# A change to a kernel

A Trainium2 kernel in Tile. Each change is traced through the code before it is run; then its result is given, and at the end why.

## The inputs

From the reference program:

~~~python
D_MODEL = 1024
BATCH = 1
SEQ = 1024
DEPTH = 1
CHUNK = 64
Q_BLOCK = 128
SB_HEAD_DIM = 64
SB_HEADS = D_MODEL // 128
SB_WIDTH = SB_HEADS * SB_HEAD_DIM
SSM_WIDTH = D_MODEL // 2
SSM_GROUP = 16
SSM_GROUPS = SSM_WIDTH // SSM_GROUP
SSM_STATE = 64
N_MEM = 256
XA_HEADS = 4
XA_HEAD_DIM = D_MODEL // XA_HEADS
D_FF = 11 * D_MODEL // 4
CONV_WIDTH = 3
RMS_EPS = 1e-6
IN_WIDTH = 3 * SB_WIDTH + SSM_WIDTH + 2 * D_MODEL
kernel_name = "hybrid_stickbreak_s5_memxattn_convffn"
_drawn_inputs = setup_inputs
def setup_inputs(seed: int = 0) -> dict:
    key = jax.random.key(seed)
    ks = jax.random.split(key, 32)
    L, D, G, P, C = DEPTH, D_MODEL, SSM_GROUPS, SSM_STATE, SSM_GROUP
    gain = lambda k: 1.0 + _normal(k, (L, D), 0.05)
    return {
        "x": _normal(ks[0], (BATCH, SEQ, D), 1.0),
        "mem": _normal(ks[1], (BATCH, N_MEM, D), 1.0),
        "norm_mix_pre": gain(ks[2]),
        "norm_mix_post": gain(ks[3]),
        "w_in": _normal(ks[4], (L, D, IN_WIDTH), D ** -0.5),
        "b_gate": _normal(ks[5], (L, 2 * D), 0.01),
        "ssm_a_re": -0.5 + _normal(ks[6], (L, G, P), 0.01),
        "ssm_a_im": jnp.pi * jnp.arange(P, dtype=jnp.float32)[None, None, :] + _normal(ks[7], (L, G, P), 0.01),
        "ssm_log_dt": jax.random.uniform(ks[8], (L, G), jnp.float32, math.log(1e-3), math.log(1e-1)),
        "ssm_b_re": _normal(ks[9], (L, G, P, C), (2 * C) ** -0.5),
        "ssm_b_im": _normal(ks[10], (L, G, P, C), (2 * C) ** -0.5),
        "ssm_c_re": _normal(ks[11], (L, G, C, P), (2 * P) ** -0.5),
        "ssm_c_im": _normal(ks[12], (L, G, C, P), (2 * P) ** -0.5),
        "ssm_d": _normal(ks[13], (L, SSM_WIDTH), 1.0),
        "ssm_w_glu": _normal(ks[14], (L, SSM_WIDTH, SSM_WIDTH), SSM_WIDTH ** -0.5),
        "ssm_b_glu": _normal(ks[15], (L, SSM_WIDTH), 0.01),
        "w_branch_attn": _normal(ks[16], (L, SB_WIDTH, D), SB_WIDTH ** -0.5),
        "w_branch_ssm": _normal(ks[17], (L, SSM_WIDTH, D), SSM_WIDTH ** -0.5),
        "w_out": _normal(ks[18], (L, D, D), D ** -0.5),
        "norm_xa_pre": gain(ks[19]),
        "norm_xa_post": gain(ks[20]),
        "norm_mem": gain(ks[21]),
        "xa_wq": _normal(ks[22], (L, D, D), D ** -0.5),
        "xa_wk": _normal(ks[23], (L, D, D), D ** -0.5),
        "xa_wv": _normal(ks[24], (L, D, D), D ** -0.5),
        "xa_wo": _normal(ks[25], (L, D, D), D ** -0.5),
        "norm_ffn_pre": gain(ks[26]),
        "norm_ffn_post": gain(ks[27]),
        "ffn_w_up": _normal(ks[28], (L, D, 2 * D_FF), D ** -0.5),
        "ffn_conv_w": _normal(ks[29], (L, CONV_WIDTH, 2 * D_FF), CONV_WIDTH ** -0.5),
        "ffn_conv_b": _normal(ks[30], (L, 2 * D_FF), 0.01),
        "ffn_w_down": _normal(ks[31], (L, D_FF, D), D_FF ** -0.5),
    }
def setup_inputs(seed=0):
    import zlib
    import numpy as np
    out = dict(_drawn_inputs(seed))
    spreads = {}
    factors = {'b_gate': 8.0,
     'ssm_a_re': 64.0,
     'ssm_b_re': 3.708,
     'ssm_b_im': 3.676,
     'ssm_c_re': 3.647,
     'ssm_c_im': 3.682,
     'ssm_b_glu': 33.472,
     'ffn_conv_b': 7.978}
    for name, (base, spread) in spreads.items():
        noise = np.random.default_rng([zlib.crc32(name.encode()), seed]).standard_normal(out[name].shape)
        drawn = base * np.exp(spread * noise) if base else spread * noise
        out[name] = __import__('jax').numpy.asarray(drawn.astype(out[name].dtype))
    for name, factor in factors.items():
        out[name] = (out[name] * factor).astype(out[name].dtype)
    return out
~~~

## The kernel

This version passes the check below. Parts that the changes do not touch are left out, as marked.

~~~python
import math
from contextlib import ExitStack, contextmanager
import concourse.bass as bass
import concourse.tile as tile
from concourse import mybir
from concourse.masks import make_identity
from concourse._compat import with_exitstack
F32 = mybir.dt.float32
F32R = mybir.dt.float32r
BF16 = mybir.dt.bfloat16
AF = mybir.ActivationFunctionType
ALU = mybir.AluOpType
# ... lines 13 to 15 left out
P = 128
S = 1024
D = 1024
KT = D // P
# ... lines 20 to 36 left out
def kernel_body(ctx: ExitStack, tc: tile.TileContext, a: dict, out: bass.AP, dbg=None):
    nc = tc.nc
    V, G, C, T = nc.vector, nc.gpsimd, nc.scalar, nc.tensor
    dma = nc.sync.dma_start
    const = ctx.enter_context(tc.tile_pool(name="const", bufs=1, side="left"))
    wpool = ctx.enter_context(tc.tile_pool(name="wpool", bufs=6, side="left"))
    dpool = ctx.enter_context(tc.tile_pool(name="dpool", bufs=1, space=DRAM))
    ha = ctx.enter_context(tc.tile_pool(name="ha", bufs=4, side="left"))
# ... lines 45 to 50 left out
    x1_d = dpool.tile([KT, P, D], F32, name="x1_d")
    x2_d = dpool.tile([KT, P, D], F32, name="x2_d")
# ... lines 53 to 72 left out
    def banks(**tags):
        outer = dict(psum)
        with tc.tile_pool(name="ps_" + "_".join(tags), bufs=1, space=PSUM, reuse_waits="tile") as pool:
# ... lines 76 to 80 left out
    def ps(tag):
        pool, w, n = psum[tag]
        return pool.tile([P, w], F32, tag=tag, name="ps_" + tag, bufs=n)
# ... lines 84 to 96 left out
    def f(ap):
        return ap.bitcast(F32)
    def wload(src, n=1024, lo=None):
        ws = wpool.tile([P, 1024], F32, tag="ws", name="ws", bufs=WS)
        wl = wpool.tile([P, 1024], F32R, tag="w", name="wl")
        wh = wpool.tile([P, 1024], F32R, tag="w", name="wh")
        dma(ws[:, :n], src)
        C.copy(wh[:, :n], ws[:, :n])
        if lo == "dma":
            C.mul(wl[:, :n], ws[:, :n], -1.0)
            G.dma_start(wl[:, :n], src, accum_op=ALU.add)
            return wh, wl
        (lo or V).tensor_tensor(wl[:, :n], ws[:, :n], f(wh[:, :n]), op=ALU.subtract)
        return wh, wl
    def mm3(acc, sh, sl, mh, ml, first, last):
        T.matmul(acc, sh, mh, start=first, stop=False)
        T.matmul(acc, sh, ml, start=False, stop=False)
        T.matmul(acc, sl, mh, start=False, stop=last)
    def split(dh, dl, src, lo=None):
        C.copy(dh, src)
        (lo or V).tensor_tensor(dl, src, f(dh), op=ALU.subtract)
    def projT_steps(acc, w, nk, hsl):
        wh, wl = w
# ... lines 120 to 123 left out
    def projT(acc, w, nk, hsl):
        drain(projT_steps(acc, w, nk, hsl))
    def projN_steps(acc, chunks, stat, lo=None, order=None, have=None):
        have = {} if have is None else have
        order = order or range(len(chunks))
        for c in order:
            if c not in have:
                have[c] = wload(chunks[c], lo=lo)
            wh, wl = have[c]
            for k2 in range(2):
                k = 2 * c + k2
                for i in range(len(acc)):
                    sh, sl = stat(i, k)
# ... lines 137 to 139 left out
    def projN(acc, chunks, stat, lo=None):
        for _ in projN_steps(acc, chunks, stat, lo):
# ... lines 142 to 146 left out
        def __call__(self, slots=1):
# ... lines 148 to 151 left out
    def pump(steps, n=1):
        for _ in range(n):
            next(steps, None)
    def drain(steps):
        for _ in steps:
            pass
    def rstd_of(pool, ss, two=False):
        r = pool.tile([P, 1], F32, tag="rstd", name="rstd", bufs=3)
        if two:
            V.tensor_tensor(r, ss[:, 0:1], ss[:, 1:2], op=ALU.add)
            V.tensor_scalar(r, r, 1.0 / D, EPS, op0=ALU.mult, op1=ALU.add)
        else:
            V.tensor_scalar(r, ss[:, 0:1], 1.0 / D, EPS, op0=ALU.mult, op1=ALU.add)
        o = pool.tile([P, 1], F32, tag="rstd2", name="rstd2", bufs=3)
        G.tensor_tensor(o, r, mhalf, op=ALU.pow)
        return o
    def norm_rows(pool, xt, xn, gain):
        ss = pool.tile([P, 2], F32, tag="ss", name="ss", bufs=3)
        C.activation(xn, xt, AF.Square, accum_out=ss[:, 0:1])
        r = rstd_of(pool, ss)
        V.scalar_tensor_tensor(xn, xt, r, gain, op0=ALU.mult, op1=ALU.mult)
    def rows_T(tag, xn, put):
        for kk in range(2):
            tp = ps(tag)
            for k in range(4):
                T.transpose(tp[:, k * P:(k + 1) * P], xn[:, (4 * kk + k) * P:(4 * kk + k + 1) * P], ident)
            put(kk, tp.rearrange("p (k t) -> p k t", k=4))
# ... lines 179 to 185 left out
    hT = [[ha.tile([P, 4, S], F32R, tag="ha", name=f"hT{j}{kk}") for kk in range(2)] for j in range(2)]
# ... lines 187 to 191 left out
    ra.enter_context(banks(m=(512, 4), f=(512, 4)))
    pa = ra.enter_context(tc.tile_pool(name="pa", bufs=1, side="right"))
    r0 = ExitStack()
    p0 = r0.enter_context(tc.tile_pool(name="p0", bufs=1, side="right", reuse_waits="tile"))
    gpre = p0.tile([P, D], F32, name="gpre")
    dma(gpre, a["g_mix_pre"].partition_broadcast(P))
    for t in range(KT):
        xt = p0.tile([P, D], F32, tag="xt", name="xt", bufs=4)
        dma(xt, a["x"][t * P:(t + 1) * P, :])
        xn = p0.tile([P, D], F32, tag="xn", name="xn", bufs=2)
# ... lines 202 to 204 left out
    def v_quad(qd, lo=None):
        acc = four("f")
# ... lines 207 to 213 left out
    drain(v_quad(0))
    def gate_early(gi, pool, tag, bufs, lo=G):
# ... lines 216 to 225 left out
        acc = projN(four("mf"[uh]), [a["w_in_N"][1, c] for c in range(4)],
                    lambda i, k: (h_hi(k, slice(4 * uh + i, S, 8)), h_lo(k, slice(4 * uh + i, S, 8))))
# ... lines 228 to 233 left out
    pq = rp.enter_context(tc.tile_pool(name="pq", bufs=1, side="right", reuse_waits="tile"))
# ... lines 235 to 248 left out
    dt, xr, xr8, mag = s32("dt"), s32("xr"), s32("xr8"), s32("mag")
    rho = pa.tile([P, 32], F32, name="rho")
    G.tensor_tensor(dt, ec, ldt, op=ALU.pow)
    V.tensor_tensor(xr, a_re, dt, op=ALU.mult)
    V.tensor_scalar(xr8, xr, 8.0, None, op0=ALU.mult)
    G.tensor_tensor(mag, ec, xr, op=ALU.pow)
    G.tensor_tensor(rho, ec, xr8, op=ALU.pow)
# ... lines 256 to 261 left out
    V.tensor_scalar(nq, nq, MAGIC, None, op0=ALU.add)
# ... lines 263 to 279 left out
    for n in (1, 2, 4):
        sh = [P, 32, n]
# ... lines 282 to 292 left out
    V.tensor_tensor(den, a_re, a_re, op=ALU.mult)
    V.tensor_tensor(t32, a_im, a_im, op=ALU.mult)
    V.tensor_tensor(den, den, t32, op=ALU.add)
    V.reciprocal(inv, den)
    V.tensor_tensor(cr, nr, a_re, op=ALU.mult)
    V.tensor_tensor(t32, ni, a_im, op=ALU.mult)
    V.tensor_tensor(cr, cr, t32, op=ALU.add)
    V.tensor_tensor(cr, cr, inv, op=ALU.mult)
    V.tensor_tensor(ci, ni, a_re, op=ALU.mult)
    V.tensor_tensor(t32, nr, a_im, op=ALU.mult)
    V.tensor_tensor(ci, ci, t32, op=ALU.subtract)
    V.tensor_tensor(ci, ci, inv, op=ALU.mult)
# ... lines 305 to 310 left out
    tx = pq.tile(gc, F32, tag="tmp", name="tx", bufs=2)
    tx2 = pq.tile(gc, F32, tag="tmp", name="tx2", bufs=2)
    crb, cib = bc(cr, 2, gc), bc(ci, 2, gc)
    V.tensor_scalar(tx2, b2, sg, None, op0=ALU.mult)
    V.tensor_tensor(X, b1, crb, op=ALU.mult)
    V.tensor_tensor(tx, tx2, cib, op=ALU.mult)
    V.tensor_tensor(X, X, tx, op=ALU.add)
    V.tensor_tensor(Xs, tx2, crb, op=ALU.mult)
    V.tensor_tensor(tx, b1, cib, op=ALU.mult)
    V.tensor_tensor(Xs, Xs, tx, op=ALU.subtract)
# ... lines 321 to 330 left out
    pb = rs.enter_context(tc.tile_pool(name="pb", bufs=1, side="right"))
    octets = {}
    def ssm_setup(o):
# ... lines 334 to 338 left out
        tb = pb.tile([P, 8, 64], F32, tag="tb", name="tb")
        tb2 = pb.tile([P, 8, 64], F32, tag="tb2", name="tb2")
        for k in range(7):
            n = 1 << k
            sh = [P, 8, n]
# ... lines 344 to 354 left out
        for q in range(2):
            gs = slice(g0 + 4 * q, g0 + 4 * q + 4)
            sh = [P, 4, 8, 16]
# ... lines 358 to 374 left out
    def ssm_front(o, q, fill):
# ... lines 376 to 378 left out
        sh = [P, 4, 8, 16]
# ... lines 380 to 394 left out
        V.tensor_tensor(F1, prb, y1b, op=ALU.mult)
        G.tensor_tensor(tq1, pib, y2b, op=ALU.mult)
        V.tensor_tensor(F1, F1, tq1, op=ALU.add)
        V.tensor_tensor(F2, prb, y2b, op=ALU.mult)
        G.tensor_tensor(tq2, pib, y1b, op=ALU.mult)
        G.tensor_tensor(F2, F2, tq2, op=ALU.subtract)
# ... lines 401 to 419 left out
        G.tensor_tensor(bp, bp, bt, op=ALU.add)
# ... lines 421 to 452 left out
        yield from v_quad(1, lo=V)
        for gi in EARLY_SSM:
            yield from gate_early(gi, pa, "vt", 1, lo=V)
    steps = ssm_fill()
# ... lines 457 to 465 left out
    drain(steps)
    rs.close()
    rg = ExitStack()
    pg = rg.enter_context(tc.tile_pool(name="pg", bufs=1, side="right", reuse_waits="tile"))
# ... lines 470 to 486 left out
    rb.enter_context(banks(z=(512, 3), w=(512, 2), o=(512, 1), f=(512, 2)))
    pat = rb.enter_context(tc.tile_pool(name="pat", bufs=2, side="right", reuse_waits="tile"))
    qk, vo, half = {}, {}, [None]
    def qk_proj(pp):
        Q = [pat.tile([P, S], F32R, tag=f"q{i}", name=f"q{i}") for i in range(2)]
        K = [pat.tile([P, S], F32R, tag=f"k{i}", name=f"k{i}") for i in range(2)]
        kl = [pat.tile([P, S], F32R, tag=f"kl{i}", name=f"kl{i}") for i in range(2)]
        qk[pp] = Q, K, kl
        for idx, hi, scale in ((4 + pp, K, 1.0), (pp, Q, 0.125)):
            w = wload(a["w_in_T"][idx])
            for h in range(2):
# ... lines 498 to 501 left out
                for i in range(2):
                    ln, xl = slice(64 * i, 64 * i + 64), slice(64 - 64 * i, 128 - 64 * i)
                    lo = kl[i][:, sl] if hi is K else ql
# ... lines 505 to 512 left out
    def att_values(pp):
# ... lines 514 to 516 left out
        for hd in range(2):
            vv = pat.tile([P, KT, P], F32R, tag="vv", name="vv")
            m_, x_ = slice(64 * hd, 64 * hd + 64), slice(64 - 64 * hd, 128 - 64 * hd)
            src = v32[:, :, 64 * hd:64 * hd + 64]
# ... lines 521 to 524 left out
    def att_weights(pp, hd, c, fill):
        Q, K, kl = qk[pp]
        ww = []
        for qi in (2 * c, 2 * c + 1):
            nk = (qi + 1) * P
            qs = slice(qi * P, (qi + 1) * P)
# ... lines 531 to 548 left out
    def att_apply(pp, hd, c, ww, fill):
        vv = vo[pp][hd]
        lanes = slice(64 * hd, 64 * hd + 64)
        xl = slice(64 - 64 * hd, 128 - 64 * hd)
        o_ps = ps("o")
        pend_w = []
        def weigh(kp, wth, wtl):
            for kt in (2 * kp, 2 * kp + 1):
                q0 = P if kt == 2 * c + 1 else 0
                for wt in (wth, wtl):
                    T.matmul(o_ps[:, q0:256], vv[:, kt], wt[:, (kt % 2) * 256 + q0:(kt % 2) * 256 + 256],
                             start=(kt == 0 and wt is wth), stop=(kt == 2 * c + 1 and wt is wtl),
                             skip_group_check=True)
        for kp in range(c + 1):
            w_ps = ps("w")
# ... lines 564 to 570 left out
            for sl in ((slice(0, 512),) if kp < c else (slice(0, 256), slice(384, 512))):
                split(wth[:, sl], wtl[:, sl], w_ps[:, sl])
            fill()
            if kp > 0:
                weigh(kp - 1, *pend_w.pop(0))
            pend_w.append((wth, wtl))
        fill()
        weigh(c, *pend_w.pop(0))
# ... lines 579 to 581 left out
        cs_ = slice((c % 2) * 256, (c % 2 + 1) * 256)
        C.copy(oT[lanes, cs_], o_ps[lanes, 0:256])
        V.tensor_copy(ox[xl, cs_], o_ps[xl, 0:256])
        if c % 2:
            dma(ox[lanes, :], ox[xl, :])
            G.tensor_tensor(oT[lanes, :], oT[lanes, :], ox[lanes, :], op=ALU.add)
            dma(oa_d[pp][lanes, (c // 2) * 512:(c // 2 + 1) * 512], oT[lanes, :])
    def att_fill(pp):
        if pp < 3:
            yield from qk_proj(pp + 1)
        for gi in EARLY_ATT[pp]:
            yield from gate_early(gi, pat, "glog", 2)
    steps = qk_proj(0)
    pend = []
    for pp in range(4):
        drain(steps)
        steps = att_fill(pp)
        fill = Fill(steps, 32 * (pp < 3) + 16 * len(EARLY_ATT[pp]), 52)
        att_values(pp)
        for n in range(8):
            pend.append((pp, n // 4, n % 4, att_weights(pp, n // 4, n % 4, fill)))
            if len(pend) == 2:
                att_apply(*pend.pop(0), fill)
    att_apply(*pend.pop(0), fill)
    drain(steps)
    rb.close()
    rm = ExitStack()
    rm.enter_context(banks(f=(512, 6), t=(512, 2)))
    pm = rm.enter_context(tc.tile_pool(name="pm", bufs=1, side="right", reuse_waits="tile"))
    mg = [pm.tile([P, S], F32, name=f"mg{i}") for i in range(KT)]
    rc_ = ExitStack()
    pc = rc_.enter_context(tc.tile_pool(name="pc", bufs=2, side="right", reuse_waits="tile"))
    gates, branch = {}, {}
    early = EARLY_SSM + sum(EARLY_ATT, ())
    def gate(br, d):
# ... lines 617 to 622 left out
        w = wload(a["w_in_T"][8 + gi])
        gates[br, d] = gt = pc.tile([P, S], F32, tag="gt", name="gt", bufs=3)
        for h in range(2):
            sl = slice(h * 512, (h + 1) * 512)
            acc = ps("f")
            projT(acc, w, KT, lambda k: (h_hi(k, sl), h_lo(k, sl)))
            C.activation(gt[:, sl], acc, AF.Sigmoid, bias=bgate[:, gi:gi + 1])
    def branch_in(br):
        oh, ol = [], []
        for i in range(4):
# ... lines 633 to 636 left out
            split(th, tl, o32)
# ... lines 638 to 640 left out
    def merge(br, d):
        oh, ol = branch[br]
        w = wload(a[("w_bs_T", "w_ba_T")[br]][d], 512)
        gt = gates[br, d]
        for h in range(2):
            sl = slice(h * 512, (h + 1) * 512)
            acc = ps("f")
# ... lines 648 to 650 left out
            else:
                V.tensor_tensor(gt[:, sl], acc, gt[:, sl], op=ALU.mult)
                G.tensor_tensor(mg[d][:, sl], mg[d][:, sl], gt[:, sl], op=ALU.add)
    memT = pc.tile([P, 2, KT, 256], F32R, name="memT", bufs=1)
    def mem_norm():
        gme = gain_row(pc, "g_mem")
        for t in range(2):
            xt = pc.tile([P, D], F32, tag="o32", name="xm")
            dma(xt, a["mem"][t * P:(t + 1) * P, :])
            xn = pc.tile([P, D], F32, tag="o32", name="xmn")
            norm_T(pc, "t", xt, xn, gme,
                   lambda kk: (memT[:, 0, 4 * kk:4 * kk + 4, t * P:(t + 1) * P],
                               memT[:, 1, 4 * kk:4 * kk + 4, t * P:(t + 1) * P]))
    def mem_k(m):
        w = wload(a["xa_wk_T"][m])
        acc = ps("t")[:, :256]
        projT(acc, w, KT, lambda k: (memT[:, 0, k, :], memT[:, 1, k, :]))
        kt32 = pc.tile([P, 512], F32, tag="kv", name="kt32")
        C.copy(kt32[:, :256], acc)
        dma(mk_d[:, m, :], kt32[:, :256])
    def mem_v(dh):
        acc = [ps("t"), ps("t")]
        for _ in projN_steps(acc, [a["xa_wv_N"][dh, c] for c in range(4)],
                             lambda i, k: (memT[:, 0, k, i * P:(i + 1) * P], memT[:, 1, k, i * P:(i + 1) * P])):
            yield
        for i in range(2):
            v32 = pc.tile([P, 512], F32, tag="kv", name="mv32")
            C.copy(v32, acc[i])
            dma(mv_d[:, i, dh * 512:(dh + 1) * 512], v32)
# ... lines 680 to 683 left out
    for br in range(2):
        for d in range(KT):
            if d + 2 < KT:
                gate(br, d + 2)
            elif br == 0:
                gate(1, d + 2 - KT)
# ... lines 690 to 692 left out
            else:
                if d % 4 == 0:
                    vs = mem_v(d // 4)
                pump(vs, 4 if d % 4 < 3 else 99)
# ... lines 697 to 699 left out
    hb = ctx.enter_context(tc.tile_pool(name="hb", bufs=4, side="left", reuse_waits="tile"))
    mT = []
    for h in range(2):
        mh = hb.tile([P, KT, 512], F32R, tag="hb", name=f"mh{h}")
        ml = hb.tile([P, KT, 512], F32R, tag="hb", name=f"ml{h}")
        for d in range(KT):
            split(mh[:, d], ml[:, d], mg[d][:, h * 512:(h + 1) * 512])
        mT.append((mh, ml))
    rm.close()
    rps = ExitStack()
    rps.enter_context(banks(m=(512, 6), t=(512, 2)))
    class OutProj:
        def __init__(self, pool, h, oT_, wname, xres, gpost, gpre, xout, put):
            self.__dict__.update(locals())
            self.xn = {}
            self.ys = [pool.tile([P, D], F32, tag="y", name="y", bufs=4) for _ in range(4)]
            self.ss = [pool.tile([P, 2], F32, tag="ss2", name="ss2", bufs=8) for _ in range(4)]
        def steps(self, dh, acc, tiles=range(4), lo=G, order=None, have=None):
            tiles = list(tiles)
            yield from projN_steps(acc, [a[self.wname][dh, c] for c in range(4)],
                                   lambda i, k: (self.oT_[0][:, k, tiles[i] * P:(tiles[i] + 1) * P],
                                                 self.oT_[1][:, k, tiles[i] * P:(tiles[i] + 1) * P]),
                                   lo=lo, order=order, have=have)
            for n, i in enumerate(tiles):
                ysl = self.ys[i][:, dh * 512:(dh + 1) * 512]
                C.activation(ysl, acc[n], AF.Square, accum_out=self.ss[i][:, dh:dh + 1])
                V.tensor_tensor(ysl, acc[n], self.gpost[:, dh * 512:(dh + 1) * 512], op=ALU.mult)
        def mm(self, dh, acc, tiles=range(4), lo=G):
            drain(self.steps(dh, acc, tiles, lo))
        tag, xr, turns, xbufs = "t", "xn", range(4), 2
        def rows(self, i):
            pool, y = self.pool, self.ys[i]
            t = 4 * self.h + i
            xr = pool.tile([P, D], F32, tag=self.xr, name="xr", bufs=self.xbufs)
            dma(xr, self.xres(t))
            r = rstd_of(pool, self.ss[i], two=True)
            V.scalar_tensor_tensor(y, y, r, xr, op0=ALU.mult, op1=ALU.add)
            dma(self.xout(t), y)
            self.xn[i] = xr if self.xr == "xn" else pool.tile([P, D], F32, tag="xn", name="xn", bufs=2)
            norm_rows(pool, y, self.xn[i], self.gpre)
        def turn(self, i):
            rows_T(self.tag, self.xn.pop(i), lambda kk, tp: self.put(i, kk, tp))
        def finish(self):
            for n in range(5):
                if n < 4:
                    self.rows(self.turns[n])
                    yield
                if n > 0:
                    self.turn(self.turns[n - 1])
                    yield
    r5 = ExitStack()
    p5 = r5.enter_context(tc.tile_pool(name="p5", bufs=1, side="right", reuse_waits="tile"))
    gmp = gain_row(p5, "g_mix_post")
    gxp = gain_row(p5, "g_xa_pre")
    h2 = [tuple(ha.tile([P, KT, 512], F32R, tag="ha", name=f"h2{n}{h}") for n in "hl") for h in range(2)]
    def mix_out(h):
        def put(i, kk, tp):
            split(*(d[:, 4 * kk:4 * kk + 4, i * P:(i + 1) * P] for d in h2[h]), tp)
        return OutProj(p5, h, mT[h], "w_out_N", lambda t: a["x"][t * P:(t + 1) * P, :], gmp, gxp,
                       lambda t: x1_d[t], put)
    m0 = mix_out(0)
    m0.mm(0, four("m"))
    m0.mm(1, four("m"))
    m1 = mix_out(1)
    m0.xr = m1.xr = "xr"
    mk = hb.tile([P, 2, KT, 256], F32R, tag="hb", name="mk")
    mv = hb.tile([P, 2, 2, D], F32R, tag="hb", name="mv")
    def mem_load():
        for dst, src in ((mk, mk_d), (mv, mv_d)):
            d3 = dst.rearrange("p s a b -> p s (a b)")
            s2_ = src.rearrange("p a b -> p (a b)")
            for i in range(2):
                sl = slice(i * 1024, (i + 1) * 1024)
                m32 = p5.tile([P, 1024], F32, tag="m32", name="m32", bufs=1)
                dma(m32, s2_[:, sl])
                split(d3[:, 0, sl], d3[:, 1, sl], m32)
                yield
    st, fin, ml = m1.steps(0, four("m")), m0.finish(), mem_load()
    pump(st, 10)
    for _ in range(7):
        pump(fin)
        pump(st, 3)
    drain(st)
    drain(fin)
    st = m1.steps(1, four("m"))
    for _ in range(4):
# ... lines 786 to 792 stand in the diff
            w = wload(a["xa_wq_T"][4 * hp + m], lo=G)
            acc = ps("m")
            yield from projT_steps(acc, w, KT, lambda k: (h2[h][0][:, k, :], h2[h][1][:, k, :]))
            split(qt[:, 0, m], qt[:, 1, m], acc)
    st, fin = xa_q(0, 0), m1.finish()
    pump(fin, 2)
    pump(st, 12)
    for _ in range(6):
        pump(fin)
        pump(st, 4)
    drain(fin)
    drain(st)
    r5.close()
    rps.close()
    rps.enter_context(banks(m=(512, 4), a=(512, 3), t=(512, 1)))
    r6 = ExitStack()
    p6 = r6.enter_context(tc.tile_pool(name="p6", bufs=1, side="right", reuse_waits="tile"))
    gap = gain_row(p6, "g_xa_post")
# ... lines 811 to 816 stand in the diff
        sc = ps("a").rearrange("p (t m) -> p t m", t=2)
        for t in range(2):
            ts_ = slice((2 * tp + t) * P, (2 * tp + t + 1) * P)
            for k in range(2):
                m = 2 * (hd % 2) + k
                mm3(sc[:, t], qt[:, 0, m, ts_], qt[:, 1, m, ts_], mk[:, 0, 2 * hd + k, :], mk[:, 1, 2 * hd + k, :],
                    k == 0, k == 1)
        fill(2)
        mx = p6a.tile([P, 2], F32, tag="mx", name="mx", bufs=2)
        V.reduce_max(mx, sc, axis=AX.X)
        V.tensor_scalar(mx, mx, -1.0 / 16, None, op0=ALU.mult)
        pt = p6a.tile(s3, F32, tag="pt", name="pt", bufs=3)
        sm = p6a.tile([P, 2], F32, tag="sm", name="sm", bufs=2)
        for t in range(2):
            C.activation(pt[:, t], sc[:, t], AF.Exp, bias=mx[:, t:t + 1], scale=1.0 / 16, accum_out=sm[:, t:t + 1])
        V.reciprocal(sm, sm)
# ... lines 833 to 840 stand in the diff
                T.transpose(tr[:, m * 256 + t * P:m * 256 + (t + 1) * P], pt[:, t, m * P:(m + 1) * P], ident)
        ph = p6a.tile(s3, F32R, tag="ph", name="ph", bufs=2)
        pl = p6a.tile(s3, F32R, tag="pl", name="pl", bufs=2)
        split(ph, pl, tr.rearrange("p (m t) -> p m t", m=2))
        fill(2)
        av = ps("a")
        for k in range(2):
# ... lines 848 to 869 stand in the diff
    p6b = r6.enter_context(tc.tile_pool(name="p6b", bufs=1, side="right", reuse_waits="tile"))
    quad = {"S4a": p6b.tile([P, 2, 4, 256], F32R, name="qS4a")}
    def operand(pool, tag, name):
        quad[name] = pool.tile([P, 2, 4, 512], F32R, tag=tag, name="q" + name)
# ... lines 874 to 931 stand in the diff
            self.wv = None
        def load_g(self):
            self.wg = wpool.tile([P, 1024], F32, tag="ws", name="wg", bufs=WS)
            dma(self.wg, a["ffn_up_T"][self.p])
        def load_v(self):
            self.wv = p7.tile([P, 1024], F32, tag="wv", name="wv")
            dma(self.wv, a["ffn_up_T"][NF + self.p])
        def add(self, name, x, y):
            self.t[name] = t = p7.tile([P, 512], F32, tag="tt", name="t" + name, bufs=4)
            V.tensor_tensor(t, x, y, op=ALU.subtract)
            return t
        def load_first(self):
            for n in ("wv", "wg"):
                w = wpool.tile([P, 1024], F32, tag="ws", name=n, bufs=WS)
                setattr(self, n, w)
                dma(w, a["ffn_up_T"][self.p + (NF if n == "wv" else 0)])
        def first(self, *prods):
            bm = {u: wpool.tile([P, 2, 512], F32R, tag="w", name="bm") for u in prods}
# ... lines 950 to 958 stand in the diff
                if u > 4:
                    split(bm[u][:, 0], bm[u][:, 1], self.t[u])
                ops[self.p, u] = bm[u]
        def operand(self, prod):
            bm = wpool.tile([P, 2, 512], F32R, tag="w", name="bm")
            lo_, hi_ = slice(0, 512), slice(512, 1024)
            if prod in (1, 2, 3):
                w, sl, n = {1: (self.wg, lo_, self.p), 2: (self.wg, hi_, self.p), 3: (self.wv, hi_, NF + self.p)}[prod]
                if self.p == 1 and prod < 3:
                    split(bm[:, 0], bm[:, 1], w[:, sl], lo=G)
                    return bm
                C.mul(bm[:, 1], w[:, sl], -1.0)
                G.dma_start(bm[:, 1], a["ffn_up_T"][n][:, sl], accum_op=ALU.add)
                C.copy(bm[:, 0], w[:, sl])
                return bm
            if prod == 5:
                src = self.add("1", self.wv[:, lo_], self.wg[:, lo_])
            elif prod == 6:
                src = self.add("2", self.wv[:, hi_], self.t["1"])
            elif prod == 7:
                src = self.add("3", self.wv[:, hi_], self.wv[:, lo_])
            else:
                if self.p == 0:
                    t2 = f(ops[0, 6])
                    src = self.add("4", self.add("4a", self.wg[:, hi_], t2[:, 0]), t2[:, 1])
                else:
                    src = self.add("4", self.wg[:, hi_], self.t["2"])
            split(bm[:, 0], bm[:, 1], src)
            return bm
    LEFT = {1: "A11", 2: "A12", 3: "S4", 4: "A22", 5: "S1", 6: "S2", 7: "S3"}
    order = []
    for p in range(1, NF):
        order += [(p, 2), (p - 1, 4), (p, 1), (p, 5), (p, 6), (p, 3), (p, 7)]
    order.append((NF - 1, 4))
    pairs = [Pair(p) for p in range(NF)]
    ops, accs, todo = {}, {}, iter(order)
    def prep():
        u = next(todo, None)
        if u is not None:
            ops[u] = pairs[u[0]].operand(u[1])
# ... lines 999 to 1005 stand in the diff
        if prod in (1, 2, 5) and cols.start == 0:
            accs[p, prod] = ps("p")
        whole = accs[p, {1: 1, 6: 1, 7: 1, 4: 1, 2: 2, 5: 5, 3: 5}[prod]]
        acc = whole[:, cols]
        alone = prod in (1, 2, 5) or (p, prod) == (0, 4)
        for k in range(4):
            ks = slice(k * P, (k + 1) * P)
            T.matmul(acc, bm[:, 0, ks], q[:, 0, k, cols], start=alone and k == 0, stop=False,
                     skip_group_check=True)
            T.matmul(acc, bm[:, 0, ks], q[:, 1, k, cols], start=False, stop=False, skip_group_check=True)
            T.matmul(acc, bm[:, 1, ks], q[:, 0, k, cols], start=False, stop=k == 3, skip_group_check=True)
# ... lines 1017 to 1026 stand in the diff
            C.copy(part(block(p, right, b)), src)
        elif first:
            C.copy(part(block(1, right, b)), src)
# ... lines 1030 to 1066 stand in the diff
        product(0, prod, PART[2])
    for right, b in ((0, 0), (1, 0), (1, 1)):
        V.tensor_tensor(block(0, right, b), block(0, right, b), block(1, right, b), op=ALU.add)
    r6.close()
    r7 = ExitStack()
    p7 = r7.enter_context(tc.tile_pool(name="p7", bufs=1, side="right", reuse_waits="tile"))
    pairs[1].load_v()
    cw = p7.tile([P, 4, 2 * NF], F32, name="cw")
    dma(cw, a["ffn_conv"])
    for n in range(LEAD):
        prep()
        if n == 1:
            pairs[2].load_g()
    conv = {}
    g_of = {}
    dr, st_ = {}, {}
    def c_scale(p, right):
        n = NF * right + p
        if right:
            c = p7.tile([P, S], F32, tag="cv", name="cv")
        else:
            c = p7.tile([P, S], F32, tag="cg", name="cg", bufs=3)
        conv[p, right] = c
        C.activation(c, place(p, right), AF.Identity, bias=cw[:, 3, n:n + 1], scale=cw[:, 2, n:n + 1])
    def c_tap(p, right, lag):
        n, c, u = NF * right + p, conv[p, right], place(p, right)
        V.scalar_tensor_tensor(c[:, lag:], u[:, :S - lag], cw[:, 2 - lag, n:n + 1], c[:, lag:],
                               op0=ALU.mult, op1=ALU.add)
    def c_gelu(p):
        C.activation(conv[p, 0], conv[p, 0], AF.Gelu_apprx_tanh)
    def c_mul(p):
        g_of[p] = g = conv.pop((p, 0))
        V.tensor_tensor(g, g, conv.pop((p, 1)), op=ALU.mult)
    def keep(dst, x, y, op):
        t = p7.tile([P, 512], F32, tag="st", name="st", bufs=5)
        V.tensor_tensor(t, x, y, op=op)
        dma(dst, t)
        return t
    def down_left(q, part):
        g0, g1 = g_of[2 * q], g_of[2 * q + 1]
        h0, h1 = slice(0, 512), slice(512, S)
        if part == 0:
            dma(sd[q][1], g1[:, h0])
            dma(sd[q][0], g0[:, h0])
            st_[q] = keep(sd[q][4], g0[:, h1], g1[:, h1], ALU.add)
            keep(sd[q][6], g0[:, h0], g0[:, h1], ALU.subtract)
            dma(sd[q][3], g1[:, h1])
        else:
            s2 = keep(sd[q][5], st_.pop(q), g0[:, h0], ALU.subtract)
            keep(sd[q][2], g1[:, h0], s2, ALU.subtract)
            g_of.pop(2 * q), g_of.pop(2 * q + 1)
    def down_load(q):
        dr[q] = p7.tile([P, 2, D], F32, tag="dr", name="dr")
        for j in range(2):
            dma(dr[q][:, j], a["ffn_down"][2 * q + j])
    def down_right(q, part):
        b = dr[q]
        h0, h1 = slice(0, 512), slice(512, D)
        if part == 0:
            st_["d", q] = keep(td[q][0], b[:, 0, h1], b[:, 0, h0], ALU.subtract)
            keep(td[q][2], b[:, 1, h1], b[:, 0, h1], ALU.subtract)
        else:
            t2 = keep(td[q][1], b[:, 1, h1], st_.pop(("d", q)), ALU.subtract)
            keep(td[q][3], b[:, 1, h0], t2, ALU.subtract)
            dr.pop(q)
    def chores(w, r):
        p, m = w - 1, w - 2
        live, done = 0 <= p < NF, 0 <= m < NF
# ... lines 1135 to 1142 left out
        elif r == 1 and live:
            c_tap(p, 1, 1)
        elif r == 2 and live:
            c_tap(p, 1, 2)
            c_scale(p, 0)
        elif r == 3 and live:
            c_tap(p, 0, 1)
        elif r == 4:
# ... lines 1151 to 1156 left out
        elif r == 5 and live:
            c_gelu(p)
    ring = []
    steps2 = [(prod, q) for prod in (2, 1, 5, 6, 3, 7, 4) for q in range(NF // 2)]
    raws, view = [], []
    def load2():
        prod, q = steps2[len(raws)]
        raw = wpool.tile([P, 2, 512], F32, tag="w", name="raw")
        raws.append(raw)
        h0, h1 = slice(0, 512), slice(512, D)
        dma(raw[:, 0], sd[q][prod - 1])
        dma(raw[:, 1], {1: a["ffn_down"][2 * q][:, h0], 2: a["ffn_down"][2 * q + 1][:, h0],
                        3: a["ffn_down"][2 * q + 1][:, h1], 4: td[q][3], 5: td[q][0], 6: td[q][1], 7: td[q][2]}[prod])
    def ring_add():
        if len(ring) < 6:
            pool, tag = ((ha, "ha"), (hb, "hb"))[len(ring) in (2, 3, 5)]
            ring.append(pool.tile([P, 2, 2, 2, 512], F32R, tag=tag, name="dn"))
    def prep2():
# ... lines 1175 to 1179 left out
        split(v[:, 0], v[:, 1], raws[n])
        raws[n] = None
    def ahead(i):
        for _ in range(2):
            if len(raws) < min(len(steps2), i + AHEAD + 4, 10 if i < 4 else 999):
                load2()
        for _ in range(2):
            if len(view) < min(len(raws), i + AHEAD + 1):
                prep2()
    last = len(order) - 1
    for s in range(last + 1):
# ... lines 1191 to 1199 left out
        product(*order[s])
# ... lines 1201 to 1204 left out
    rps.enter_context(banks(d=(512, 8)))
    bank_b = [ps("d") for _ in range(4)]
    bank_a = [ps("d") for _ in range(4)]
    for _ in range(6):
        ring_add()
    y = [hb.tile([P, 4, D], F32, tag="hb", name="y0"), None]
    h0, h1 = slice(0, 512), slice(512, D)
    def mm_step(acc, v, tiles, first, last):
        for i in tiles:
            sl = slice(i * P, (i + 1) * P)
# ... lines 1215 to 1217 left out
    def out_row(i, t, ss, two):
        xt = p8.tile([P, D], F32, tag="x2t", name="x2t", bufs=3)
        dma(xt, x2_d[t])
        rr = rstd_of(p8, ss, two=two)
        yt = y[t // 4][:, i]
        for sl in ((slice(0, D),) if t < KT - 1 else (h0, h1)):
            V.scalar_tensor_tensor(yt[:, sl], yt[:, sl], rr, xt[:, sl], op0=ALU.mult, op1=ALU.add)
# ... lines 1225 to 1227 left out
    def tail0():
        for i in range(4):
            ss = sums()
            jk = p8.tile([P, D], F32, tag="jk", name="jk", bufs=2)
            C.activation(jk, y[0][:, i], AF.Square, accum_out=ss[:, 0:1])
            V.tensor_tensor(y[0][:, i], y[0][:, i], gfo, op=ALU.mult)
            yield
            out_row(i, i, ss, False)
            yield
    i2, t0 = 0, None
    for prod in (2, 1, 5, 6, 3, 7):
        acc = bank_b if prod in (2, 5, 3) else bank_a
        for k in range(NF // 2):
            ahead(i2)
# ... lines 1242 to 1244 left out
            elif i2 == 1:
                chores(NF, 3)
            elif i2 == 2:
                chores(NF, 4)
                chores(NF, 5)
            elif i2 == 3:
                chores(NF + 1, 0)
            elif i2 == 4:
                chores(NF + 1, 4)
                r7.close()
                r8 = ExitStack()
                p8 = r8.enter_context(tc.tile_pool(name="p8", bufs=1, side="right", reuse_waits="tile"))
                gfo = gain_row(p8, "g_ffn_post")
                y[1] = ha.tile([P, 4, D], F32, tag="ha", name="y1")
            if t0 is not None and k % 2:
                pump(t0, 2)
            mm_step(acc, view[i2], range(4), prod in (2, 1, 5) and k == 0, k == NF // 2 - 1)
            view[i2] = None
            i2 += 1
        for i in range(4):
            if prod == 2:
                C.copy(y[0][:, i, h0], acc[i])
            elif prod == 5:
                C.copy(y[1][:, i, h1], acc[i])
            elif prod == 6:
                C.copy(y[0][:, i, h1], acc[i])
            else:
                dst = {1: y[0][:, i, h0], 3: y[0][:, i, h1], 7: y[1][:, i, h1]}[prod]
                V.tensor_tensor(dst, acc[i], dst, op=ALU.add)
        if prod == 3:
            t0 = tail0()
    drain(t0)
    ss1 = [sums() for _ in range(4)]
    for i in range(4):
        for k in range(NF // 2):
            if i == 0:
                ahead(i2 + k)
            if k == 3 + i and i == 0:
                for j in range(4):
                    jk = p8.tile([P, D], F32, tag="jk", name="jk", bufs=2)
                    C.activation(jk[:, h1], y[1][:, j, h1], AF.Square, accum_out=ss1[j][:, 1:2])
                    V.tensor_tensor(y[1][:, j, h1], y[1][:, j, h1], gfo[:, h1], op=ALU.mult)
            mm_step(bank_a, view[i2 + k], (i,), False, k == NF // 2 - 1)
        jk = p8.tile([P, D], F32, tag="jk", name="jk", bufs=2)
        C.activation(jk[:, h0], bank_a[i], AF.Square, accum_out=ss1[i][:, 0:1])
# ... lines 1290 to 1299 left out
def layout(i):
# ... lines 1301 to 1304 left out
    for dst, src in (("g_mix_pre", "norm_mix_pre"), ("g_mix_post", "norm_mix_post"), ("g_xa_pre", "norm_xa_pre"),
# ... lines 1306 to 1312 left out
    are, aim = i["ssm_a_re"].T, i["ssm_a_im"].T
# ... lines 1314 to 1327 left out
    o["xa_wo_N"] = _tile_N(i["xa_wo"])
# ... lines 1329 to 1346 left out
~~~

## The check

Each version is built for the chip and then run in the instruction-level simulator with its race detector on. The run must end, and the outputs must be finite and agree with the reference within bounds. A version can fail by a data race, a semaphore race, a deadlock, NaN or inf, wrong values, a read of memory that it has not written, or a refusal by the build. The simulator fills memory that was never written with NaN and refuses most reads of bytes that still belong to an earlier tile. Tile gives a tile its slot at its first write; tiles of one tag take their slots in the order in which the code first writes them, while other ready work may be reordered; a deadlock over slots is found when the kernel is built.

## Change 1, to the kernel above

~~~diff
--- before.py
+++ after.py
@@ -786,7 +786,7 @@
         pump(st, 6)
         pump(ml)
     drain(st)
-    q2, o2 = {}, {}
+    q2, o2 = {}, [None] * 4
     def xa_q(h, hp):
         q2[h, hp] = qt = hb.tile([P, 2, 4, 512], F32R, tag="hb", name=f"q2_{h}{hp}")
         for m in range(4):
@@ -811,6 +811,43 @@
     gfp = gain_row(p6, "g_ffn_pre")
     r6a = ExitStack()
     p6a = r6a.enter_context(tc.tile_pool(name="p6a", bufs=1, side="right", reuse_waits="tile"))
+    have, yu, su = {}, {}, {}
+    def unit(u, tag, plan, los):
+        yu[u] = [p6.tile([P, D], F32, tag="y", name="y", bufs=4) for _ in range(2)]
+        su[u] = [p6.tile([P, 2], F32, tag="ss2", name="ss2", bufs=8) for _ in range(2)]
+        seq = [(dh, c) for dh, *chunks in plan for c in chunks]
+        n_lo = 0
+        for n, (dh, c) in enumerate(seq):
+            for x in seq[n:n + 3]:
+                if x not in have:
+                    if len(have) == 3:
+                        have.pop(next(iter(have)))
+                    have[x] = wload(a["xa_wo_N"][x], lo=los[n_lo % len(los)])
+                    n_lo += 1
+            if n % 4 == 0:
+                acc = [ps(tag)[:, :512] for _ in range(2)]
+            wh, wl = have[dh, c]
+            for k2 in range(2):
+                ds_ = slice(k2 * 512, (k2 + 1) * 512)
+                for i in range(2):
+                    sh, sl = (o2[u][:, j, 2 * c + k2, i * P:(i + 1) * P] for j in range(2))
+                    mm3(acc[i], sh, sl, wh[:, ds_], wl[:, ds_], n % 4 == 0 and k2 == 0, n % 4 == 3 and k2 == 1)
+                    yield
+            if n % 4 == 3:
+                for i in range(2):
+                    ysl = yu[u][i][:, dh * 512:(dh + 1) * 512]
+                    C.activation(ysl, acc[i], AF.Square, accum_out=su[u][i][:, dh:dh + 1])
+                    V.tensor_tensor(ysl, acc[i], gap[:, dh * 512:(dh + 1) * 512], op=ALU.mult)
+    xn_of = {}
+    def rows(u, i):
+        y, t = yu[u][i], 2 * u + i
+        xr = p6.tile([P, D], F32, tag="xn", name="xr", bufs=2)
+        dma(xr, x1_d[t])
+        r = rstd_of(p6, su[u][i], two=True)
+        V.scalar_tensor_tensor(y, y, r, xr, op0=ALU.mult, op1=ALU.add)
+        dma(x2_d[t], y)
+        norm_rows(p6, y, xr, gfp)
+        xn_of[u, i] = xr
     s3 = [P, 2, 256]
     def xa_score(h, hd, tp, fill):
         qt = q2[h, hd // 2]
@@ -833,8 +870,9 @@
         V.tensor_tensor(pt, pt, bc(sm, 2, s3), op=ALU.mult)
         return pt
     def xa_weigh(h, hd, tp, pt, fill):
-        if h not in o2:
-            o2[h] = tuple(ha.tile([P, KT, 512], F32R, tag="ha", name=f"o2{n}{h}") for n in "hl")
+        u = 2 * h + tp
+        if o2[u] is None:
+            o2[u] = ha.tile([P, 2, KT, 256], F32R, tag="ha", name=f"o2{u}")
         tr = ps("a")
         for m in range(2):
             for t in range(2):
@@ -848,22 +886,22 @@
             m = slice((2 * hd + k) * P, (2 * hd + k + 1) * P)
             for i in range(2):
                 mm3(av[:, k * 256:(k + 1) * 256], mv[:, 0, i, m], mv[:, 1, i, m], ph[:, i], pl[:, i], i == 0, i == 1)
-        qs = slice(tp * 256, (tp + 1) * 256)
-        split(o2[h][0][:, 2 * hd:2 * hd + 2, qs], o2[h][1][:, 2 * hd:2 * hd + 2, qs],
-              av.rearrange("p (m t) -> p m t", m=2))
+        ms = slice(2 * hd, 2 * hd + 2)
+        split(o2[u][:, 0, ms], o2[u][:, 1, ms], av.rearrange("p (m t) -> p m t", m=2))
     ahead = {0: (0, 1), 4: (1, 0), 8: (1, 1)}
     pend = []
     steps = iter(())
     for n, (h, hd, tp) in enumerate((h, hd, tp) for h in range(2) for hd in range(4) for tp in range(2)):
         if n % 4 == 0:
             drain(steps)
-            steps = xa_q(*ahead[n]) if n in ahead else iter(())
+            steps = xa_q(*ahead[n]) if n in ahead else unit(0, "m", ((0, 0, 1, 2, 3), (1, 0, 1, 2, 3)), (V,))
             fill = Fill(steps, 32, 16)
         pend.append((h, hd, tp, xa_score(h, hd, tp, fill)))
         if len(pend) == 3:
             xa_weigh(*pend.pop(0), fill)
     for u in pend:
         xa_weigh(*u, fill)
+    drain(steps)
     r6a.close()
     rps.close()
     rps.enter_context(banks(p=(512, 6), t=(512, 2)))
@@ -874,58 +912,54 @@
     def hl(name, c):
         q = quad["S4a" if name == "S4" and c < 2 else name]
         return [q[:, j, :, c * P:(c + 1) * P] for j in range(2)]
-    def tmp(tag):
-        return p6b.tile([P, 4, P], F32, tag=tag, name=tag)
-    r11, r21 = {}, {}
-    def put(h):
-        def go(i, kk, tp):
-            c = 2 * h + i % 2
-            if i < 2:
-                split(*hl(("A11", "A12")[kk], c), tp)
+    def spare(u, i, n):
+        return yu[u][i][:, n * 512:(n + 1) * 512].rearrange("p (k t) -> p k t", k=4)
+    late = {}
+    def turn(u, i):
+        r11, r, t, t3 = spare(u, 0, 0), spare(u, 1, 0), spare(u, 1, 1), spare(u, 0, 1)
+        def put(kk, tp):
+            if i == 0:
                 if kk == 0:
-                    r11[c] = tmp("r11")
-                    C.copy(r11[c], tp)
-                return
-            if kk == 0:
-                r21[c] = r = tmp("r")
+                    C.copy(r11, tp)
+                    late[u] = lambda: split(*hl("A11", u), r11)
+                    if "A11" in quad:
+                        late.pop(u)()
+                else:
+                    split(*hl("A12", u), tp)
+            elif kk == 0:
                 C.copy(r, tp)
-                t = tmp("t")
-                V.tensor_tensor(t, r11[c], tp, op=ALU.subtract)
-                split(*hl("S3", c), t)
-                return
-            r = r21.pop(c)
-            V.tensor_tensor(r, tp, r, op=ALU.add)
-            t = tmp("t")
-            V.tensor_tensor(t, r, r11.pop(c), op=ALU.subtract)
-            split(*hl("S1", c), r)
-            split(*hl("S2", c), t)
-            ah, al = hl("A12", c)
-            V.tensor_tensor(t, f(ah), t, op=ALU.subtract)
-            V.tensor_tensor(t, t, f(al), op=ALU.add)
-            split(*hl("S4", c), t)
-            split(*hl("A22", c), tp)
-        return go
-    def xa_out(h, o):
-        u = OutProj(p6, h, o, "xa_wo_N", lambda t: x1_d[t], gap, gfp, lambda t: x2_d[t], put(h))
-        u.turns = (0, 2, 1, 3)
-        return u
-    def pbanks(n):
-        return [ps("p") for _ in range(n)]
-    a0 = xa_out(0, o2[0])
-    a0.mm(0, pbanks(4), lo=V)
-    a0.mm(1, pbanks(4), lo=V)
-    operand(ha, "ha", "A12")
-    operand(ha, "ha", "A11")
+                V.tensor_tensor(t3, r11, tp, op=ALU.subtract)
+            else:
+                V.tensor_tensor(r, tp, r, op=ALU.add)
+                V.tensor_tensor(t, r, r11, op=ALU.subtract)
+                split(*hl("S1", u), r)
+                split(*hl("S2", u), t)
+                ah, al = hl("A12", u)
+                V.tensor_tensor(t, f(ah), t, op=ALU.subtract)
+                V.tensor_tensor(t, t, f(al), op=ALU.add)
+                split(*hl("S4", u), t)
+                split(*hl("S3", u), t3)
+                split(*hl("A22", u), tp)
+        rows_T("t", xn_of.pop((u, i)), put)
     for n in ("S1", "S2", "S3", "A22"):
         operand(hb, "hb", n)
-    a1 = xa_out(1, o2[1])
-    st, fin = a1.steps(0, pbanks(4)), a0.finish()
-    pump(st, 10)
-    for _ in range(7):
-        pump(fin)
-        pump(st, 3)
-    drain(st)
-    drain(fin)
+    operand(ha, "ha", "A12")
+    by_hand = ctx.enter_context(ExitStack())
+    by_hand.enter_context(tc.manual_schedule(engines={mybir.EngineType.PE}))
+    def paced(st, *work):
+        for n, go in work:
+            pump(st, n)
+            go()
+        drain(st)
+    BACK, ON = (1, 1, 2, 3, 0), (0, 0, 1, 2, 3)
+    paced(unit(1, "p", (BACK, ON), (V,)), (1, lambda: rows(0, 0)), (10, lambda: rows(0, 1)),
+          (4, lambda: turn(0, 0)), (8, lambda: turn(0, 1)))
+    operand(ha, "ha", "A11")
+    late.pop(0)()
+    BACK, ON = (0, 1, 2, 3, 0), (1, 0, 1, 2, 3)
+    paced(unit(2, "p", (BACK, ON), (V, G)), (1, lambda: rows(1, 0)), (10, lambda: rows(1, 1)),
+          (4, lambda: turn(1, 0)), (8, lambda: turn(1, 1)))
+    operand(ha, "ha", "S4")
     class Pair:
         def __init__(self, p):
             self.p, self.t = p, {}
@@ -950,9 +984,9 @@
             b11, b21, b12, b22 = (w[:, sl] for w in (self.wg, self.wv) for sl in (slice(0, 512), slice(512, 1024)))
             for u in prods:
                 if u < 4:
-                    split(bm[u][:, 0], bm[u][:, 1], {1: b11, 2: b21, 3: b22}[u], lo=V if u == 3 else G)
+                    split(bm[u][:, 0], bm[u][:, 1], {1: b11, 2: b21, 3: b22}[u])
                     continue
-                src = self.t[u] = tmp("t" if u == 6 else "r").rearrange("p k t -> p (k t)")
+                src = self.t[u] = p6b.tile([P, 512], F32, tag=f"t{u}", name="tb", bufs=1)
                 x, y_ = {5: (b12, b11), 6: (b22, self.t.get(5)), 7: (b22, b12)}[u]
                 V.tensor_tensor(src, x, y_, op=ALU.subtract)
             for u in prods:
@@ -999,7 +1033,7 @@
     def place(p, right):
         return uu[:, 2 * (p % 2) + right]
     def block(p, right, b):
-        return place(p, right).rearrange("p (h b t) -> p h b t", h=2, b=2)[:, :, b]
+        return place(p, right).rearrange("p (c b t) -> p c b t", c=4, b=2)[:, :, b]
     FULL = slice(0, 512)
     def product(p, prod, cols=FULL):
         bm, q = ops[p, prod], quad["S4a" if prod == 3 and cols.stop == 256 else LEFT[prod]]
@@ -1017,10 +1051,8 @@
         right, b = {1: (0, 0), 2: (0, 0), 3: (1, 0), 6: (1, 0), 5: (1, 1), 7: (1, 1), 4: (0, 1)}[prod]
         first = p == 0 and prod != 4
         def part(x):
-            if cols == FULL:
-                return x
-            return x[:, cols.start // 256, cols.start % 256:cols.start % 256 + cols.stop - cols.start]
-        src = acc.rearrange("p (h t) -> p h t", h=2) if cols == FULL else acc
+            return x[:, cols.start // P:cols.stop // P]
+        src = acc.rearrange("p (c t) -> p c t", t=P)
         if (p, prod) == (0, 4):
             V.tensor_tensor(block(0, 0, 1), src, block(1, 1, 1), op=ALU.add)
         elif prod in (2, 5, 6, 4):
@@ -1030,37 +1062,35 @@
         else:
             dst = block(p, right, b)
             V.tensor_tensor(dst, src, dst, op=ALU.add)
-    have = {}
-    drain(a1.steps(1, pbanks(2), (0, 2), have=have))
-    have.pop(0)
-    st = a1.steps(1, pbanks(2), (1, 3), order=(1, 2, 3, 0), have=have)
-    a1.rows(0)
+    BACK, ON = (1, 1, 2, 3, 0), (0, 0, 1, 2, 3)
+    st = unit(3, "p", (BACK, ON), (V, G))
+    pump(st, 1)
+    rows(2, 0)
+    pump(st, 10)
+    rows(2, 1)
     pump(st, 4)
-    have[0] = wload(a["xa_wo_N"][1, 0], lo=G)
+    turn(2, 0)
+    pump(st, 8)
+    turn(2, 1)
+    pump(st, 1)
     pairs[0].load_first()
-    a1.rows(2)
-    pump(st, 4)
     pairs[0].first(1, 2)
     pump(st, 4)
     pairs[0].first(5, 6)
-    a1.turn(0)
     drain(st)
-    operand(ha, "ha", "S4")
     uu = ha.tile([P, 4, S], F32, tag="ha", name="uu")
+    rows(3, 0)
+    rows(3, 1)
     pairs[0].first(3, 7)
-    a1.turn(2)
-    a1.rows(1)
     PART = (slice(0, 256), slice(256, 384), slice(384, 512))
+    for prod in (1, 2, 5, 6, 3, 7):
+        product(0, prod, PART[0])
+    turn(3, 0)
     for n, prod in enumerate((1, 2, 5, 6, 3, 7)):
-        product(0, prod, PART[0])
-        if n == 1:
-            a1.rows(3)
-        if n == 3:
-            a1.turn(1)
-    for prod in (1, 2, 5, 6, 3, 7):
         product(0, prod, PART[1])
+        if n == 2:
+            turn(3, 1)
     pairs[1].load_g()
-    a1.turn(3)
     for j in range(2):
         dma(f(quad["S4"][:, j, :, 0:256]), f(quad["S4a"][:, j]))
     for prod in (1, 2, 5, 6, 3, 7):
~~~

### Trace

1. Diff by hunk:
   - `o2` becomes a list of four.
   - New `unit`, `rows`, `have/yu/su`: p6 tags `y` (4), `ss2` (8), `xn` (2); wpool tags `w`, `ws`; PSUM tag `m` or `p`.
   - `xa_weigh` writes `o2[u]`, [P,2,8,256], ha tag.
   - The last four score rounds are filled by `unit(0, "m", ...)`, drained before `r6a.close()`.
   - `tmp` tiles are replaced by `spare` views of `yu`; new `turn`; operands A12, A11, S4 move; PE is put under `tc.manual_schedule`.
   - `first` uses tags t5, t6, t7. `block`, `part` and `src` get a 128-column interleave. The last unit and the part products are reordered.

2. `o2` slots. One tile is 2*8*256*4 = 16 KiB, the size of an ha slot. The four ha slots hold h2[0] hi/lo and h2[1] hi/lo. `o2[0]` and `o2[1]` are first written by the weigh calls made at n = 2 and 3, and need h2[0] released. Its last readers are `xa_q(0,1)`, traced up to the drain at n = 4, partly after that first write. Can this lock? Those readers use `m` banks, wpool and q2_01, none of which waits on an `a` bank, and PE is not yet hand-ordered, so ready work proceeds. `o2[2]` at n = 10 against `xa_q(1,1)` has the same form: q2_11 needs q2_01, whose scores ended at n = 7. The old code asked for both slots at once; this one asks for fewer.

3. `unit(0)` begins at n = 12. The weigh of (0,3,0), n = 6, is traced at n = 8, so every k of `o2[0]` is written. It yields 8*4 = 32 times, matching `Fill(steps, 32, 16)`. It takes two of four `m` banks per dh.

4. Weight window. Unit 0 has seq (0,0)..(0,3),(1,0)..(1,3). At n = 0 three chunks load, filling six `w` slots. At n = 1, (0,3) pops (0,0), whose four mm3 are already traced. It ends with `have` = (1,1),(1,2),(1,3).
   - Unit 1, `(1,1,2,3,0)`, starts on exactly those; its (1,0) pops (1,1) after use. It ends with (0,1),(0,2),(0,3).
   - Unit 2, `(0,1,2,3,0)`, matches and ends with (1,1)..(1,3), where unit 3 begins. No chunk is evicted before use.
   - Each dh gets all four chunks; `start` falls at n%4==0, k2==0, the first product of mm3, and stop at n%4==3, k2==1. One group per bank, so no `first_mm` of another group clears its bits.

5. `y` slots, four. Units 0 and 1 fill them. `yu[2]` is first written after n = 3 of unit 2 and needs `yu[0]` free. The last reader of `yu[0][0]` is the deferred `split(*hl("A11", 0), r11)`, run by `late.pop(0)()` before unit 2. It needs the A11 slot, meaning `o2[1]` released, whose matmuls all precede it. For u = 1 "A11" is already in `quad`, so the split runs inside `turn`. `yu[3]` needs `turn(1,1)`, traced in unit 2. No cycle.

6. Does `spare` overwrite live rows? `r11` and `t3` lie in `yu[u][0]`, `r` and `t` in `yu[u][1]`: four disjoint 512-column halves. `turn(u,0)` copies r11 after `rows(u,0)` has stored and normalized y, and `turn(u,1)` follows `rows(u,1)`. Those WAR edges are on tile accesses and tracked. Transposes read `xn_of`, a different tile. `xn` has two slots, and two turns precede each new pair of rows.

7. Algebra. For i = 0, kk 0 is A11 and kk 1 is A12; i = 1 gives A21, A22. t3 = A11-A21 = S3; r = A22+A21 = S1; t = S1-A11 = S2; then A12-t with both halves of A12 = S4. These match the removed code. Each vector op has at most one PSUM input. S4 for u = 0, 1 goes to `S4a`, and `quad["S4"]` exists before `turn(2,1)`.

8. Slots of the operands. ha order is A12 (after o2[0]), A11 (o2[1]), S4 (o2[2]), uu (o2[3]); each first write follows the unit that last reads the tile replaced. hb: S1, S2, S3, A22 replace mk, mv, q2_10, q2_11, all finished. The tags and order left for the FFN ring are as before.

9. Token layout. Unit u covers tiles 2u and 2u+1; the top half goes to column block u and the bottom half to the same block. In uu, token = 256c + 128b + t, which is `(c b t)` with c=4, b=2. `part` on 0:256 gives blocks 0:2, on 256:384 block 2, on 384:512 block 3; `src` gives [P,2,128], [P,1,128], [P,1,128]. FULL gives 4 of 4. Conv taps see natural order.

10. Final unit and `first`. Before `load_first`, 1+10+4+8+1 = 24 steps have run, so chunks n = 0..5 are used and all eight are loaded. `first(1,2)` takes the two slots of n = 5; four steps finish n = 6, and `first(5,6)` takes those; drain finishes n = 7, then `first(3,7)`. That is six exactly, with no wait on later PE work. `t6` reads `self.t[5]`, set one pass earlier; tags t5, t6, t7 are separate.

11. Part products. PART[0] needs units 0 and 1; PART[1] unit 2, turned earlier; PART[2] unit 3, after `turn(3,1)`. Does a PART[1] start disturb the bank? `first_mm` clears bits of the whole 2 KiB bank, not data, per the Trainium skill's PSUM page. All six PART[0] products, including 6, 7 and 3 that add to banks 1 and 5, are traced before the first PART[1] start, and PE runs in that order. Three accumulators plus rotating unit banks fit six `p` banks.

12. Hand order on PE. No printed line closes `by_hand`, so it covers the FFN too. Does any later slot need PE work traced after it? Ring tiles replace operands already multiplied; `mm_step` follows `ahead`. Lines 1191 to 1204 and the value of AHEAD are left out. Transposes of `turn` wait on `rows` traced earlier, and those wait on finished units.

13. Space. During the scores: p6 gain rows 8, y 16, xn 8, with p6a pt 6, ph 4, pl 4 = 46 KiB, plus about 21 small slots of at most 32 bytes = 672 bytes. p7 on the same left base holds wv 4, tt 8, cv 4, cg 12, st 10, dr 8 = 46 KiB plus cw. With NF = 22, cw is 4*44*4 = 704 bytes. So the new overlap stays below a peak that already builds. p6b is 8+6 = 14 KiB, as before.

14. Weighing: no fault follows from the printed lines. The riskiest new access is the deferred A11 split out of `yu[0][0]`, closed by `late.pop(0)()` before unit 2 writes that slot. What remains is a slot cycle under PE hand order in unprinted FFN lines. The forecast is a pass.

Verdict before the run: it passes the check (chance of passing: 82 in 100).

### Result

The version passed the check. It also gave the right result on a Trainium2 chip.

## Why change 1 passed

A near version deadlocked:

~~~text
DeadlockException: Deadlock detected!
Tile ws_9820 (needed by I-9823, InstDMACopy from kernel.py::103) is waiting for a slot of tag 'ws' (without tag= or offset=, a tile's tag is its name) of pool 'wpool' (bufs=2); all of that tag's slots are held by wg_9812, wv_9810.
If the tiles on a line above must be live at the same time, raise bufs= for their tag or give some of them another tag.
  line 1370, in kernel: with tile.TileContext(nc) as tc:
~~~

From that version to this one:

~~~diff
--- before.py
+++ after.py
@@ -812,28 +812,31 @@
     r6a = ExitStack()
     p6a = r6a.enter_context(tc.tile_pool(name="p6a", bufs=1, side="right", reuse_waits="tile"))
-    have, yu, su = {0: {}, 1: {}}, {}, {}
+    have, yu, su = {}, {}, {}
     def unit(u, tag, plan, los):
         yu[u] = [p6.tile([P, D], F32, tag="y", name="y", bufs=4) for _ in range(2)]
         su[u] = [p6.tile([P, 2], F32, tag="ss2", name="ss2", bufs=8) for _ in range(2)]
+        seq = [(dh, c) for dh, *chunks in plan for c in chunks]
         n_lo = 0
-        for dh, *chunks in plan:
-            acc = [ps(tag)[:, :512] for _ in range(2)]
-            for n, c in enumerate(chunks):
-                if c not in have[dh]:
-                    have[dh][c] = wload(a["xa_wo_N"][dh, c], lo=los[n_lo % len(los)])
+        for n, (dh, c) in enumerate(seq):
+            for x in seq[n:n + 3]:
+                if x not in have:
+                    if len(have) == 3:
+                        have.pop(next(iter(have)))
+                    have[x] = wload(a["xa_wo_N"][x], lo=los[n_lo % len(los)])
                     n_lo += 1
-                wh, wl = have[dh][c]
-                for k2 in range(2):
-                    ds_ = slice(k2 * 512, (k2 + 1) * 512)
-                    for i in range(2):
-                        sh, sl = (o2[u][:, j, 2 * c + k2, i * P:(i + 1) * P] for j in range(2))
-                        mm3(acc[i], sh, sl, wh[:, ds_], wl[:, ds_], n == 0 and k2 == 0, n == 3 and k2 == 1)
-                        yield
-            have[1 - dh].clear()
-            have[dh] = {c: have[dh][c] for c in chunks[1:]}
-            for i in range(2):
-                ysl = yu[u][i][:, dh * 512:(dh + 1) * 512]
-                C.activation(ysl, acc[i], AF.Square, accum_out=su[u][i][:, dh:dh + 1])
-                V.tensor_tensor(ysl, acc[i], gap[:, dh * 512:(dh + 1) * 512], op=ALU.mult)
+            if n % 4 == 0:
+                acc = [ps(tag)[:, :512] for _ in range(2)]
+            wh, wl = have[dh, c]
+            for k2 in range(2):
+                ds_ = slice(k2 * 512, (k2 + 1) * 512)
+                for i in range(2):
+                    sh, sl = (o2[u][:, j, 2 * c + k2, i * P:(i + 1) * P] for j in range(2))
+                    mm3(acc[i], sh, sl, wh[:, ds_], wl[:, ds_], n % 4 == 0 and k2 == 0, n % 4 == 3 and k2 == 1)
+                    yield
+            if n % 4 == 3:
+                for i in range(2):
+                    ysl = yu[u][i][:, dh * 512:(dh + 1) * 512]
+                    C.activation(ysl, acc[i], AF.Square, accum_out=su[u][i][:, dh:dh + 1])
+                    V.tensor_tensor(ysl, acc[i], gap[:, dh * 512:(dh + 1) * 512], op=ALU.mult)
     xn_of = {}
     def rows(u, i):
~~~

The tight place is unit 3, where `pairs[0].load_first()` takes `ws` tiles for `wv` and `wg`. The message gives that tag bufs=2, so both slots are gone. The last traced read of `wv` is in `pairs[0].first(3, 7)`, after `drain(st)`; that of `wg` is later still, in `operand` for product 4 of pair 0 (`self.add("4a", self.wg[:, hi_], t2[:, 0])`). A `wload` in between needs a `ws` slot. Its `wh` and `wl` also come before the `bm` tiles of `first(3, 7)` in tag `w`, so those tiles cannot be written ahead of it.

In this version 1+10+4+8+1 = 24 steps precede `load_first`, which is chunks n = 0..5. `for x in seq[n:n + 3]` at n = 5 loads the last chunk, (0,3). No `wload` of `xa_wo_N` remains.

The near version loaded only on arrival: `if c not in have[dh]`. After the same 24 steps (0,2) and (0,3) were still unloaded, as the diff shows no change to the steps. The next pump had to load one while the slots were "held by wg_9812, wv_9810". That `ws_9820` is the (0,2) load is likely; the message names only the tile and its DMA.

The deciding rule, slots given at first write and in code order within a tag, is Tile's; the slot count and the holders come from the message. The near version produced no program.

The trace in hindsight. The forecast was right. Step 10 decided it: "24 steps have run, so chunks n = 0..5 are used and all eight are loaded" is the fact that the near version lacks. The step then counted only the six `w` slots; the two `ws` slots held by `wv` and `wg` were never asked about. Step 4 supports it, since its window contents recount correctly for all four units.

Step 13 is false in "on the same left base": `p6` and `p7` both have `side="right"`. Its sums, 46 KiB each with 672 and 704 bytes, recount.

Step 12 rested on left-out lines and an unprinted AHEAD. The result settles its doubt over slot cycles under the PE hand order, and the space doubt of step 13.

To carry over. When weight loads are interleaved with another loader that shares a small staging tag, count which loads are traced between that loader's tiles and their last read. Do this for every tag in the load, the staging tag as well as the operand tag.
